# A change to a kernel

A Trainium2 kernel in Tile. Each change is traced through the code before it is run; then its result is given, and at the end why.

## The inputs

From the reference program:

~~~python
D_MODEL = 1024
BATCH = 1
SEQ = 256
DEPTH = 1
SB_HEADS = 8
SB_HEAD_DIM = 64
SB_WIDTH = SB_HEADS * SB_HEAD_DIM
DIFF_HEADS = 4
DIFF_HEAD_DIM = 64
DIFF_V_DIM = 2 * DIFF_HEAD_DIM
DIFF_QK_WIDTH = DIFF_HEADS * 2 * DIFF_HEAD_DIM
DIFF_V_WIDTH = DIFF_HEADS * DIFF_V_DIM
N_BRANCHES = 2
IN_WIDTH = 3 * SB_WIDTH + 2 * DIFF_QK_WIDTH + DIFF_V_WIDTH + N_BRANCHES * D_MODEL
Q_BLOCK = 128
N_EXPERTS = 32
TOP_K = 4
D_EXPERT = D_MODEL
SWIGLU_LIMIT = 7.0
SWIGLU_ALPHA = 1.702
RMS_EPS = 1e-6
N_MOD = 6
kernel_name = 'hybrid_sb_diffattn_moe_block'
_drawn_inputs = setup_inputs
def setup_inputs(seed: int = 0) -> dict:
    key = jax.random.key(seed)
    ks = jax.random.split(key, 24)
    D = D_MODEL
    L = DEPTH
    def nrm(k, shape, std):
        return jax.random.normal(k, shape, jnp.float32) * std
    return {
        'x': nrm(ks[0], (BATCH, SEQ, D), 1.0),
        'c': nrm(ks[1], (BATCH, D), 1.0),
        'w_mod': nrm(ks[2], (L, D, N_MOD * D), 0.5 * D ** -0.5),
        'b_mod': nrm(ks[3], (L, N_MOD * D), 0.01),
        'g_pre_mix': 1.0 + nrm(ks[4], (L, D), 0.05),
        'g_post_mix': 1.0 + nrm(ks[5], (L, D), 0.05),
        'w_in': nrm(ks[6], (L, D, IN_WIDTH), D ** -0.5),
        'lambda_q1': nrm(ks[7], (L, DIFF_HEAD_DIM), 0.1),
        'lambda_k1': nrm(ks[8], (L, DIFF_HEAD_DIM), 0.1),
        'lambda_q2': nrm(ks[9], (L, DIFF_HEAD_DIM), 0.1),
        'lambda_k2': nrm(ks[10], (L, DIFF_HEAD_DIM), 0.1),
        'g_subln': 1.0 + nrm(ks[11], (L, DIFF_V_DIM), 0.05),
        'w_branch_sb': nrm(ks[12], (L, SB_WIDTH, D), SB_WIDTH ** -0.5),
        'w_branch_diff': nrm(ks[13], (L, DIFF_V_WIDTH, D), DIFF_V_WIDTH ** -0.5),
        'w_out': nrm(ks[14], (L, D, D), D ** -0.5),
        'g_pre_ffn': 1.0 + nrm(ks[15], (L, D), 0.05),
        'g_post_ffn': 1.0 + nrm(ks[16], (L, D), 0.05),
        'w_router': nrm(ks[17], (L, D, N_EXPERTS), D ** -0.5),
        'b_router': nrm(ks[18], (L, N_EXPERTS), 0.01),
        'w_gate_up': nrm(ks[19], (L, N_EXPERTS, D, 2 * D_EXPERT), D ** -0.5),
        'b_gate_up': nrm(ks[20], (L, N_EXPERTS, 2 * D_EXPERT), 0.01),
        'w_down': nrm(ks[21], (L, N_EXPERTS, D_EXPERT, D), D_EXPERT ** -0.5),
        'b_down': nrm(ks[22], (L, N_EXPERTS, D), 0.01),
    }
def setup_inputs(seed=0):
    import zlib
    import numpy as np
    out = dict(_drawn_inputs(seed))
    spreads = {}
    factors = {'lambda_k1': 200.0,
     'lambda_q2': 8.0,
     'lambda_k2': 8.0,
     'g_post_ffn': 4.062,
     'b_router': 2.814,
     'b_gate_up': 8.0,
     'b_down': 8.0,
     'lambda_q1': 64.0}
    for name, (base, spread) in spreads.items():
        noise = np.random.default_rng([zlib.crc32(name.encode()), seed]).standard_normal(out[name].shape)
        drawn = base * np.exp(spread * noise) if base else spread * noise
        out[name] = __import__('jax').numpy.asarray(drawn.astype(out[name].dtype))
    for name, factor in factors.items():
        out[name] = (out[name] * factor).astype(out[name].dtype)
    return out
~~~

## The kernel

This version passes the check below. Parts that the changes do not touch are left out, as marked.

~~~python
from contextlib import ExitStack
import concourse.bass as bass
import concourse.tile as tile
from concourse import mybir
from concourse._compat import with_exitstack
FT = mybir.dt.float32
FR = mybir.dt.float32r
I32 = mybir.dt.int32
U32 = mybir.dt.uint32
AF = mybir.ActivationFunctionType
OP = mybir.AluOpType
AX = mybir.AxisListType
PSUM = bass.MemoryType.PSUM
D = 1024
S = 256
NK = D // 128
E = 32
TOPK = 4
EPS = 1e-6
LAM_INIT = 0.2
N_SPLIT = 2
EXP_LN = "natural_log_exp_and_others"
ENGINES = [mybir.EngineType.PE, mybir.EngineType.Activation, mybir.EngineType.DVE, mybir.EngineType.Pool]
FREE = (0, E - 1)
CHUNKS = ((64, 32), (96, 32), (128, 64), (192, 64))
class Slots:
    def __init__(self, nc):
        self.nc = nc
        self.items = []
        self.queue = {}
        self.gone = set()
        self.pools = {}
        self.tiles = {}
        self.parts = {}
        self.halves = {}
        self.behind = {}
        self.issued = 0
    def occupant(self, name, slot):
        self.queue.setdefault(slot, []).append(name)
    def add(self, src, shape, slot, pieces=1):
        self.items.append((src, shape, slot, pieces))
        self.occupant(len(self.items) - 1, slot)
        return len(self.items) - 1
    def ready(self, name, slot):
        q = self.queue[slot]
        at = q.index(name)
        return slot in self.pools and all(o in self.gone for o in q[:at])
    def pump(self):
        while self.issued < len(self.items):
            src, shape, slot, pieces = self.items[self.issued]
            if not self.ready(self.issued, slot):
                return
            t = self.pools[slot].tile([128] + list(shape), FT, name=f"w{slot}", tag=f"w{slot}")
            if not isinstance(src, list):
                src = [src[:, i * shape[0] // pieces:(i + 1) * shape[0] // pieces] for i in range(pieces)]
            n = shape[0] // len(src)
            parts = [(t[:, i * n:(i + 1) * n], part) for i, part in enumerate(src)]
            self.tiles[self.issued] = t
            self.parts[self.issued] = parts
            now = parts[:len(parts) // 2] if self.issued in self.halves else parts
            for i, at in self.halves.items():
                if at == self.issued:
                    now = now + self.parts[i][len(self.parts[i]) // 2:]
            for dst, part in now:
                self.nc.sync.dma_start(dst, part)
            for dst, part in self.behind.get(self.issued, ()):
                self.nc.sync.dma_start(dst, part)
            self.issued += 1
    def data(self, name, slot, shape, dt=FT):
        assert self.ready(name, slot), name
        return self.pools[slot].tile(shape, dt, name=name, tag=f"w{slot}")
    def again(self, i, slot):
        src, shape, _, _ = self.items[i]
        self.tiles[i] = self.pools[slot].tile([128] + list(shape), FT, name=f"w{slot}", tag=f"w{slot}")
        self.nc.gpsimd.dma_start(self.tiles[i], src)
    def done(self, *names):
        self.gone.update(names)
        self.pump()
    def get(self, i):
        return self.tiles[i]
@with_exitstack
def hybrid_layer(ctx: ExitStack, tc: tile.TileContext, x, c, w_mod, b_mod, g_pre_mix, g_post_mix,
# ... lines 83 to 87 left out
    W = Slots(nc)
    def rows_of(src, q, n):
        return src[q * n * 128:(q + 1) * n * 128].rearrange("(k p) f -> p k f", p=128)
    def pairs_of(src, q, n):
        return src[q * n * 128:(q + 1) * n * 128].rearrange("(p k) f -> p k f", k=n)
    def mod_item(g, q, slot, pieces=1):
        c0, width = MODS[g]
        n = 4096 // width
        i_mod.setdefault(g, []).append(W.add(rows_of(w_mod[0, :, c0:c0 + width], q, n), (n, width), slot, pieces))
    def win_item(g, slot, pieces=1):
        i_win.append(W.add(w_in[0, :, g * 512:(g + 1) * 512].rearrange("(k p) f -> p k f", p=128), (8, 512), slot,
                           pieces))
    MODS = {"g": (2048, 1024), "h": (3072, 1024), "s": (4096, 1024), "f": (5120, 1024)}
# ... lines 101 to 113 left out
    W.halves = {i: i_mod["a", 1][0] for i in i_win}
# ... lines 115 to 119 left out
    for name, slot in (("sb", 4), ("df", 5), ("gt", 6), ("yT", 7)):
# ... lines 121 to 126 left out
    def moe_slot():
        return order[(len(W.items) - i_moe) % len(order)]
# ... lines 129 to 135 left out
    early = ctx.enter_context(tc.tile_pool(name="early", bufs=1))
    for slot in range(8):
        W.pools[slot] = early
    keep = ctx.enter_context(tc.tile_pool(name="keep", bufs=1))
    small = ctx.enter_context(tc.tile_pool(name="small", bufs=2))
# ... lines 141 to 144 left out
    xt = tokens.enter_context(tc.tile_pool(name="tokens", bufs=1, side="right")).tile([128, 2, D], FT, name="xt")
# ... lines 146 to 162 left out
    def feature(k, base=0):
        at = base + k // 2 * 256 + k % 2
        return slice(at, at + 255, 2)
    ident = keep.tile([128, 128], FT, name="ident")
# ... lines 167 to 169 left out
    ones = keep.tile([128, 128], FT, name="ones")
    nc.vector.memset(ones, 1.0)
    eps = keep.tile([128, 1], FT, name="eps")
    nc.vector.memset(eps, EPS)
    iota = keep.tile([128, S], FT, name="iota")
    nc.gpsimd.iota(iota, pattern=[[1, S]], base=1, channel_multiplier=0, allow_small_or_imprecise_dtypes=True)
    cols = keep.tile([128, 89], FT, name="cols")
    modc = keep.tile([128, 48], FT, name="modc")
    af = keep.tile([128, NK], FT, name="af")
    bcol = keep.tile([128, E * 16], FT, name="bcol")
    br = keep.tile([128, E], FT, name="br")
    ggf = keep.tile([128, NK], FT, name="ggf")
    comb = keep.tile([128, 2, E], FT, name="comb")
    rank = keep.tile([128, 2, E], FT, name="rank")
    arm = keep.tile([1, E + 1], I32, name="arm")
    cnt = keep.tile([1, E], I32, name="cnt")
    rs = keep.tile([128, 2], FT, name="rs")
    m8 = keep.tile([128, 2, 8], FT, name="m8")
    oh = keep.tile([128, 2, TOPK, E], FT, name="oh")
    msk = keep.tile([128, 2, E], FT, name="msk")
    def col(name, n=NK):
        return cols[:, cuts[name]:cuts[name] + n]
    state_act = {}
    def rstd_of(ssum, n, name, w=1, more=None, out=None):
        r = small.tile([128, w], FT, name=name + "_r") if out is None else out
        bias = eps
        if more is not None:
            bias = small.tile([128, 1], FT, name="rb")
            nc.scalar.activation(bias, more, AF.Identity, bias=eps, scale=1.0 / n)
        nc.scalar.activation(r, ssum, AF.Ln, bias=bias, scale=1.0 / n)
        state_act["exp"] = nc.scalar.activation(r, r, AF.Exp, scale=-0.5)
        return r
    class Mod:
        def __init__(self, g, psp, sbp, mtag, ptag, stag):
            self.g, self.psp, self.sbp, self.ptag, self.stag = g, psp, sbp, ptag, stag
            self.c0, self.width = MODS[g]
            self.w = self.width // 4
            self.ps = psp.tile([128, self.w], FT, name="ps_mod", tag=mtag)
        def step(self, q):
            n = 4096 // self.width
            wt = W.get(i_mod[self.g][q])
            for kk in range(n):
                k = q * n + kk
                for s in range(4):
                    state_act["step"] = mm(self.ps[32 * s:32 * s + 32, :], cact[:, k, :],
                                           wt[:, kk, self.w * s:self.w * (s + 1)],
                                           start=(k == 0), stop=(k == NK - 1), skip_group_check=True)
            W.done(i_mod[self.g][q])
        def spread(self, k):
            wt = W.get(i_mod[self.g][k // 4])[:, k % 4, :]
            if k == 0:
                self.acc = self.sbp.tile([128, self.width], FT, name="mod_acc", tag="macc", bufs=1)
                nc.vector.tensor_scalar(self.acc, wt, sg[:, k:k + 1], None, op0=OP.mult)
            else:
                nc.vector.scalar_tensor_tensor(self.acc, wt, sg[:, k:k + 1], self.acc, op0=OP.mult, op1=OP.add)
            if k % 4 == 3:
                W.done(i_mod[self.g][k // 4])
        def gather_spread(self):
            for s in range(4):
                mm(self.ps[32 * s:32 * s + 32, :], ones[:, :32], self.acc[:, self.w * s:self.w * (s + 1)],
                   start=True, stop=True, skip_group_check=True)
            self.finish()
        def finish(self):
            rw = self.sbp.tile([128, self.w], FT, name="mod_rows", tag=self.stag)
            nc.vector.tensor_copy(rw, self.ps)
            nj = self.w // 128
            pt = self.psp.tile([128, nj, 128], FT, name="ps_modt", tag=self.ptag)
            for j in range(nj):
                at = feature(j) if self.g in ("h", "s") else slice(j * 128, (j + 1) * 128)
                state_act["mod"] = nc.tensor.transpose(pt[:, j, :], rw[:, at], ident)
            m0 = self.c0 // 128
            b0 = cuts["b_mod"] + m0
# ... lines 242 to 245 left out
    def mod(m):
        return modc[:, 8 * m:8 * m + 8]
    def bcast_row(dst, colt, psp, ptag, copy=nc.vector.tensor_copy):
        for h in range(2):
            pb = psp.tile([128, 4, 128], FT, name="ps_bc", tag=ptag)
            for j in range(4):
                k = 4 * h + j
                nc.tensor.transpose(pb[:, j, :], colt[:, k:k + 1].to_broadcast([128, 128]), ident)
            copy(dst[h], pb.rearrange("p a b -> p (a b)"))
    hx = ctx.enter_context(tc.tile_pool(name="hx", bufs=1))
    left = ExitStack()
    mq = left.enter_context(tc.tile_pool(name="mixl", bufs=1))
    dram = ctx.enter_context(tc.tile_pool(name="dram", bufs=1, space=bass.MemoryType.DRAM))
    x1_far = dram.tile([128, 2, D], FT, name="x1_far")
    def late_slot(slot):
        W.pools[slot] = ctx.enter_context(tc.tile_pool(name=f"late{slot}", bufs=1))
        W.pump()
    def close_left():
        left.close()
        late_slot(8)
    with tc.tile_pool(name="mix", bufs=1, side="right") as mp, \
            tc.tile_pool(name="work", bufs=3, side="right") as wk, \
            tc.tile_pool(name="psp", bufs=3, space=PSUM) as psp, tc.tile_pool(name="psa", bufs=4, space=PSUM) as psa, \
            tc.tile_pool(name="psm", bufs=1, space=PSUM) as psm:
        def proj_ps(shape, name):
            return psp.tile(shape, FT, name=name, tag="p")
        def att_ps(shape, name):
            return psa.tile(shape, FT, name=name, tag="a")
        def wk3(shape, name, dt=FT):
            return wk.tile(shape, dt, name=name, tag="tc", bufs=3)
        cact = mp.tile([128, NK, 32], FT, name="cact")
        wra = mp.tile([128, NK, E], FT, name="wra")
        cst = mp.tile([128, E], FT, name="cst")
        sumi = mp.tile([128, E], FT, name="sumi")
        nc.vector.tensor_reduce(sumi, ident.rearrange("p (s e) -> p e s", e=E), AX.X, OP.add)
        wr = mp.tile([128, NK, E], FT, name="wr")
        nuinc = mp.tile([128, 128], FT, name="nuinc")
# ... lines 283 to 285 left out
        ustr = mp.tile([128, 128], FT, name="ustr")
        nc.gpsimd.tensor_tensor(ustr, ones, nuinc, op=OP.add)
        nones = mp.tile([128, 128], FT, name="nones")
        nc.vector.memset(nones, -1.0)
        dist = mp.tile([128, 384], FT, name="dist")
# ... lines 291 to 297 left out
        lv = mp.tile([128, 4, 64], FT, name="lv")
        pc = proj_ps([128, NK], "ps_c")
        nc.tensor.transpose(pc, crow, ident[:8, :8])
        nc.vector.tensor_copy(cols[:, 0:8], pc)
        sg = mp.tile([128, NK], FT, name="sg")
        nc.scalar.activation(sg, col("c"), AF.Exp, scale=-1.0)
        nc.vector.tensor_scalar(sg, sg, 1.0, None, op0=OP.add)
        nc.vector.reciprocal(sg, sg)
        nc.vector.tensor_tensor(sg, sg, col("c"), op=OP.mult)
        nc.vector.tensor_copy(cact, sg[:, :, None].to_broadcast([128, NK, 32]))
        def make_cols():
            pc = proj_ps([128, 128], "ps_c")
            nc.tensor.transpose(pc[:, :81], rows, ident[:81, :81])
            nc.vector.tensor_copy(cols[:, 8:89], pc[:, :81])
            pc2 = proj_ps([128, 2, 12], "ps_c2")
            for j in range(2):
                nc.tensor.transpose(pc2[:, j, :], rows2[:, j:j + 255:2], ident[:12, :12])
            for i, n, at in ((0, 8, cuts["b_mod"] + 24), (8, 4, cuts["g_pre_ffn"])):
                nc.vector.tensor_copy(cols[:, at:at + 2 * n].rearrange("p (s j) -> p j s", j=2), pc2[:, :, i:i + n])
        y1 = first[:, 0:2, :]
        pys = []
        def make_y():
            for t in range(2):
                ss = small.tile([128, 1], FT, name="ss")
                nc.scalar.activation(y1[:, t, :], xt[:, t, :], AF.Square, accum_out=ss)
                r = rstd_of(ss, D, "rx")
                nc.vector.tensor_scalar(y1[:, t, :], xt[:, t, :], r, None, op0=OP.mult)
            for k2 in range(4):
                pys.append(att_ps([128, 2, S], "ps_y"))
# ... lines 327 to 332 left out
        am = mp.tile([128, NK], FT, name="am")
        hT = hx.tile([128, 2, NK, S], FR, name="hT", tag="hT")
        def mod_half(g, half, then=None):
            m = Mod((g, half), psm, wk, "m", "m", "tc")
            m.step(0)
            if then:
                with tc.issue_after(state_act["step"].ins):
                    then()
            m.finish()
        def make_h(half):
            ks = slice(4 * half, 4 * half + 4)
            nc.vector.scalar_tensor_tensor(am[:, ks], mod(1)[:, ks], 1.0, col("g_pre_mix")[:, ks], op0=OP.add,
                                           op1=OP.mult)
            for k in range(4 * half, 4 * half + 4):
                hx = wk3([128, S], "hx")
                nc.scalar.activation(hx, pys[k // 2][:, k % 2, :], AF.Identity, bias=mod(0)[:, k:k + 1],
                                     scale=am[:, k:k + 1])
                nc.vector.tensor_copy(hT[:, 0, k, :], hx)
                state_act["h"] = nc.vector.tensor_tensor(hT[:, 1, k, :], hx, hT[:, 0, k, :].bitcast(FT),
                                                         op=OP.subtract)
        def split(w):
            hi = mq.tile(list(w.shape), FR, name="whi", tag="wh", bufs=N_SPLIT)
            lo = mq.tile(list(w.shape), FR, name="wlo", tag="wl", bufs=N_SPLIT)
            nc.scalar.copy(hi, w)
            nc.vector.tensor_tensor(lo, w, hi.bitcast(FT), op=OP.subtract)
            return hi, lo
        def passes(w_pair, x_pair):
            return ((w_pair[0], x_pair[0]), (w_pair[0], x_pair[1]), (w_pair[1], x_pair[0]))
# ... lines 361 to 384 left out
        def next_quarter():
            split_ahead(N_SPLIT)
            return ready.pop(0)
# ... lines 388 to 402 left out
        def unit_V(g, q, dst):
# ... lines 404 to 406 left out
            for t in range(2):
# ... lines 408 to 413 left out
                if q == 3:
                    nc.scalar.copy(dst[:, t, :], ps)
        def to(dst, scale=None):
            def evac(f0, ps):
                if f0:
                    nc.vector.tensor_scalar(dst[:, f0:f0 + 2, :], ps, scale or 1.0, None, op0=OP.mult)
                else:
                    nc.scalar.activation(dst[:, f0:f0 + 2, :], ps, AF.Copy, scale=scale or 1.0)
            return evac
# ... lines 423 to 444 left out
        def diagonal(t):
            dg = t.rearrange("p (a b) -> p a b", b=128)[:, 0:3:2, :]
            nc.gpsimd.affine_select(out=dg, in_=dg, pattern=[[0, 2], [1, 128]], compare_op=OP.is_gt, fill=0.0,
                                    base=0, channel_multiplier=-1)
        def sb_z(hp):
# ... lines 450 to 457 left out
            for s in range(2):
                ab = wk.tile([128, 384], FT, name="ab", tag="ta", bufs=4)
# ... lines 460 to 462 left out
                rm = wk.tile([128, 384], FT, name="rm", tag="tb", bufs=2)
# ... lines 464 to 467 left out
        def sb_c(hp):
            pzs, rms = sbt[hp]
            aTs = []
            for pz, rm in zip(pzs, rms):
                mm(pz, nuinc, rm, start=False, stop=False, skip_group_check=True)
                mm(pz[:, 128:256], nones, rm[:, 256:384], start=False, stop=True, skip_group_check=True)
                aT = wk3([128, 384], "aT")
                nc.scalar.activation(aT, pz, AF.Exp)
                diagonal(aT)
                aTs.append(aT)
            sbt[hp] = aTs
# ... lines 479 to 492 left out
        lp = mp.tile([128, 2, 64], FT, name="lp")
        ls = mp.tile([128, 2], FT, name="ls")
        lam = mp.tile([128, 1], FT, name="lam")
        gsub = mp.tile([128, 1], FT, name="gsub")
        def find_lambda():
            with tc.issue_after(state_act["h"].ins):
                nc.vector.tensor_tensor(lp, lv[:, 0:4:2, :], lv[:, 1:4:2, :], op=OP.mult)
            nc.vector.tensor_reduce(ls, lp, AX.X, OP.add)
            nc.scalar.activation(ls, ls, AF.Exp)
            nc.vector.tensor_tensor(lam, ls[:, 0:1], ls[:, 1:2], op=OP.subtract)
            nc.vector.tensor_scalar(lam, lam, LAM_INIT, None, op0=OP.add)
            nc.vector.tensor_scalar(gsub, col("g_subln", 1), 1.0 - LAM_INIT, None, op0=OP.mult)
        dft = {}
        cut = (slice(0, 128), slice(128, 384))
        def df_z(h):
            qd, kd, _ = data["df"]
            slope = 2.0 ** (-2.0 * (h + 1))
            mx = small.tile([128, 2, 2], FT, name="mx")
            sm = small.tile([128, 2, 2], FT, name="sm")
# ... lines 512 to 517 left out
            for s in range(2):
                z = wk.tile([128, 384], FT, name="z", tag="ta", bufs=4)
# ... lines 520 to 533 left out
        def df_o(h):
# ... lines 535 to 539 left out
            wT = wk.tile([128, 384], FT, name="wT", tag="tb", bufs=2)
# ... lines 541 to 547 left out
            sd = small.tile([128, 2], FT, name="sd")
# ... lines 549 to 556 left out
        def df_t(h):
            od = dft[h]
            yd = data["yd"]
            pt = att_ps([128, S], "ps_ot")
            for qb in range(2):
                nc.tensor.transpose(pt[:, qb * 128:(qb + 1) * 128], od[:, qb, :], ident)
            nc.scalar.activation(yd[0][:, h, :], pt, AF.Copy, scale=gsub)
            nc.vector.scalar_tensor_tensor(yd[1][:, h, :], pt, gsub, yd[0][:, h, :].bitcast(FT), op0=OP.mult,
                                           op1=OP.subtract)
        mods = {}
        def mod_step(g, k):
            if k == 0:
                mods[g] = Mod(g, psm, wk, "m", "m", "tc")
            mods[g].spread(k)
        def mod_part(g, q):
            if q == 0:
                mods[g] = Mod(g, psm, wk, "m", "m", "tc")
            mods[g].step(q)
            if q == 1:
                mods[g].finish()
        def mod_end(g):
            mods[g].gather_spread()
        def preload_exp_ln():
            nc.scalar.preload_act_table_set(EXP_LN)
        def late_loads():
            with tc.issue_after(state_act["h"].ins):
                nc.gpsimd.dma_start(br, bass.AP(tensor=b_router.tensor, offset=b_router.offset, ap=[[0, 128], [1, E]]))
                nc.gpsimd.dma_start(wr.rearrange("p (q k) e -> p q (k e)", k=2),
                                    w_router[0].rearrange("(q p k) e -> p q (k e)", p=128, k=2))
                for i, src in enumerate((lambda_q1, lambda_k1, lambda_q2, lambda_k2)):
                    nc.gpsimd.dma_start(lv[:, i, :], bass.AP(tensor=src.tensor, offset=src.offset,
                                                             ap=[[0, 128], [1, 64]]))
        after = {}
# ... lines 590 to 595 left out
        before = {0: ((mod_half, "c", 0, make_cols), (make_y,), (mod_half, "a", 0), (make_h, 0)), 2: ((mod_half, "c", 1),),
                  3: ((mod_half, "a", 1),), 4: ((make_h, 1), (late_loads,))}
# ... lines 598 to 612 left out
        gtm = [wk.tile([128, 512], FT, name="gtm", tag="ta", bufs=4) for _ in range(2)]
        ggm = mp.tile([128, NK], FT, name="ggm")
# ... lines 615 to 629 left out
        mg = hx.tile([128, 2, NK, S], FR, name="mg", tag="hT")
# ... lines 631 to 646 left out
        W.done("gt", "yT")
        nc.vector.tensor_tensor(ggf, mod(5), col("g_post_ffn"), op=OP.mult)
        pso, pqs, xTs, tms, sss = {}, {}, {}, {}, {}
        pr = psm.tile([128, 2, E], FT, name="ps_r", tag="m")
        def out_unit(k2, h):
            if k2 == 0:
                for t in range(2):
                    pso[t, h] = att_ps([128, 512], "ps_out")
            wp = next_quarter()
            for t in range(2):
                for kk in range(2):
                    k = 2 * k2 + kk
                    for i, (w, a) in enumerate(passes(wp, (0, 1))):
                        mm(pso[t, h], mg[:, a, k, t * 128:(t + 1) * 128], w[:, kk, :],
                           start=(k == 0 and i == 0), stop=(k == NK - 1 and i == 2), skip_group_check=True)
        ss1 = small.tile([128, 2, 2], FT, name="ss1")
        ss2 = small.tile([128, 2, 2], FT, name="ss2")
        def out_half(t, h):
            if h == 0 and t:
                both = wk.tile([128, 2, 512], FT, name="tm2", tag="macc", bufs=1)
                tms[t, 0], tms[t, 1] = both[:, 0, :], both[:, 1, :]
            elif not t:
                tms[t, h] = wk.tile([128, 512], FT, name="tm", tag="ta", bufs=4)
            sq = wk3([128, 512], "sq")
            nc.scalar.activation(sq, pso[t, h], AF.Square, accum_out=ss1[:, h, t:t + 1])
            nc.vector.tensor_tensor(tms[t, h], pso[t, h], gtm[h], op=OP.mult)
        ro = [None, None]
        def new_x(t, h):
            hs = slice(h * 512, (h + 1) * 512)
            nc.vector.scalar_tensor_tensor(xt[:, t, hs], tms[t, h], ro[t], xt[:, t, hs], op0=OP.mult,
                                           op1=OP.add)
            nc.scalar.activation(pso[t, h], xt[:, t, hs], AF.Square, accum_out=ss2[:, h, t:t + 1])
        def route_T(t, h):
            px = proj_ps([128, 4, 128], "ps_x1")
            for j in range(4):
                k = 4 * h + j
                nc.tensor.transpose(px[:, j, :], xt[:, t, feature(k)], ident)
            xTs[t, h] = wk3([128, 4, 128], "xT")
            if h:
                nc.scalar.copy(xTs[t, h], px)
            else:
                nc.vector.tensor_copy(xTs[t, h], px)
        def route_mm(t, h):
            if h == 0:
                pqs[t] = att_ps([128, 128], "ps_q")
            for s in range(4):
                mm(pqs[t][32 * s:32 * s + 32, :], wra[:, 4 * h + s, :], xTs[t, h][:, s, :], start=(h == 0),
                   stop=(h == 1), skip_group_check=True)
        top = {}
        def route_top(t):
            if t == 0:
                top["lg"] = wk3([128, 2, E], "lg")
                top["ix"] = small.tile([128, 2, 8], U32, name="ix")
            lgs, ix = top["lg"], top["ix"]
            lq = wk3([128, 128], "lq")
            nc.vector.tensor_copy(lq, pqs[t])
            pl = att_ps([128, E], "ps_l")
            mm(pl, lq, sumi, start=True, stop=True)
            nc.vector.scalar_tensor_tensor(lgs[:, t], pl, rs[:, t:t + 1], cst, op0=OP.mult, op1=OP.add)
            nc.vector.max(m8[:, t, :], lgs[:, t])
            nc.vector.max_index(ix[:, t], m8[:, t, :], lgs[:, t])
        def route_rank():
            ixf = small.tile([128, 2, TOPK], FT, name="ixf")
            nc.vector.tensor_scalar(ixf, top["ix"][:, :, :TOPK], 1.0, None, op0=OP.add)
            nc.vector.tensor_tensor(oh.rearrange("p t j e -> p (t j) e"),
                                    iota[:, None, :E].to_broadcast([128, 2 * TOPK, E]),
                                    ixf.rearrange("p t j -> p (t j)")[:, :, None].to_broadcast([128, 2 * TOPK, E]),
                                    op=OP.is_equal)
            state_act["msk"] = nc.vector.tensor_reduce(msk, oh.rearrange("p t j e -> p t e j"), AX.X, OP.add)
            mm(pr.rearrange("p t e -> p (t e)"), ustr, msk.rearrange("p t e -> p (t e)"), start=True, stop=False,
               skip_group_check=True)
            mm(pr[:, 1, :], ones, msk[:, 0, :], start=False, stop=True, skip_group_check=True)
            nc.vector.scalar_tensor_tensor(rank, pr, 1.0, msk, op0=OP.add, op1=OP.mult)
        def normed(t, h, part):
            hs = slice(h * 512, (h + 1) * 512)
            x = xt[:, t, hs].rearrange("p (m j) -> p j m", j=2)
            hi, lo = (xn[:, t, a, hs].rearrange("p (j m) -> p j m", j=2) for a in range(2))
            if part == 0:
                nc.scalar.activation(hi, x, AF.Copy, scale=rs[:, t:t + 1])
            else:
                nc.vector.scalar_tensor_tensor(lo, x, rs[:, t:t + 1], hi.bitcast(FT), op0=OP.mult, op1=OP.subtract)
        for k2 in range(4):
            for h in range(2):
# ... lines 730 to 733 left out
                        if h:
                            ro[t] = rstd_of(ss1[:, 1, t:t + 1], D, "ro", more=ss1[:, 0, t:t + 1])
        close_left()
        for t in range(2):
            for h in range(2):
                new_x(t, h)
            nc.scalar.dma_start(x1_far[:, t, :], xt[:, t, :])
            rstd_of(ss2[:, 1, t:t + 1], D, "rs", more=ss2[:, 0, t:t + 1], out=rs[:, t:t + 1])
        for t in range(2):
            for h in range(2):
                route_T(t, h)
        xn = hx.tile([128, 2, 2, D], FR, name="xn", tag="hT")
        for t in range(2):
# ... lines 747 to 755 left out
        route_rank()
        with tc.issue_after(state_act["msk"].ins):
            for t in range(2):
                normed(t, 1, 1)
# ... lines 760 to 762 left out
    pairs = ctx.enter_context(tc.tile_pool(name="pairs", bufs=1, side="right"))
    mk = ctx.enter_context(tc.tile_pool(name="moe", bufs=1, side="right"))
    wk = ctx.enter_context(tc.tile_pool(name="ework", bufs=1, side="right"))
    aov = mk.tile([128, 256], FT, name="aov")
    rp = mk
    bd = wk.tile([2 * E, 512], FT, name="bd", tag="st_e")
    for h in range(2):
        nc.gpsimd.dma_start(bd[h * E:(h + 1) * E, :], b_down[0, :, h * 512:(h + 1) * 512])
    psy = ctx.enter_context(tc.tile_pool(name="psy", bufs=1, space=PSUM))
    pst = ctx.enter_context(tc.tile_pool(name="pst", bufs=2, space=PSUM))
    yps = [[psy.tile([128, 512], FT, name=f"y{t}{h}") for h in range(2)] for t in range(2)]
    def counts():
        pn = pst.tile([1, E], FT, name="ps_n", tag="t")
        for t in range(2):
            mm(pn, ones[:, 0:1], msk[:, t, :], start=(t == 0), stop=(t == 1))
        cf = wk.tile([1, 3, E + 2], FT, name="cf", tag="so")
        nc.vector.memset(cf, 0.0)
        nc.vector.tensor_copy(cnt, pn)
        nc.vector.tensor_scalar(cf[:, 0, 2:E], pn[:, 1:E - 1], 64.0, None, op0=OP.is_gt)
        nc.vector.scalar_tensor_tensor(cf[:, 1, 0:E], cf[:, 0, 0:E], 2.0, cf[:, 0, 1:E + 1], op0=OP.mult, op1=OP.add)
        nc.vector.tensor_scalar(cf[:, 2, 0:E], pn, 96.0, 4.0, op0=OP.is_gt, op1=OP.mult)
        for e in FREE:
            nc.vector.tensor_scalar(cf[:, 2, e:e + 1], pn[:, e:e + 1], 64.0, 4.0, op0=OP.is_gt, op1=OP.mult)
        nc.vector.tensor_reduce(cf[:, 1, E:E + 1], cf[:, 2, 0:E], AX.X, OP.max)
        nc.vector.tensor_tensor(cf[:, 1, E - 1:E], cf[:, 1, E - 1:E], cf[:, 1, E:E + 1], op=OP.add)
        nc.vector.tensor_copy(arm, cf[:, 1, 0:E + 1])
    def weights():
        pw = rp.tile([128, 2, TOPK], FT, name="pw")
        ng = rp.tile([128, 2], FT, name="ng")
        nc.vector.tensor_scalar(ng, m8[:, :, 0], -1.0, None, op0=OP.mult)
        sm4 = rp.tile([128, 2], FT, name="sm4")
        for t in range(2):
            nc.scalar.activation(pw[:, t, :], m8[:, t, :TOPK], AF.Exp, bias=ng[:, t:t + 1], accum_out=sm4[:, t:t + 1])
        nc.vector.reciprocal(sm4, sm4)
        nc.vector.tensor_tensor(pw, pw, sm4[:, :, None].to_broadcast([128, 2, TOPK]), op=OP.mult)
        for t in range(2):
            nc.vector.tensor_tensor(oh[:, t], oh[:, t], pw[:, t, :, None].to_broadcast([128, TOPK, E]), op=OP.mult)
            nc.vector.tensor_reduce(comb[:, t, :], oh[:, t].rearrange("p j e -> p e j"), AX.X, OP.add)
    psg = ctx.enter_context(tc.tile_pool(name="psg", bufs=1, space=PSUM))
    def modulated(dst, src, k):
        if k % 2:
            nc.scalar.activation(dst, src, AF.Identity, bias=bf[:, k:k + 1], scale=af[:, k:k + 1])
        else:
            nc.vector.tensor_scalar(dst, src, af[:, k:k + 1], bf[:, k:k + 1], op0=OP.mult, op1=OP.add)
    def sorted_feature(k):
        at = k // 4 * 512 + k % 2 * 256 + k % 4 // 2 * 128
        return slice(at, at + 128)
    def gather(experts, s0, C, tag, between=None):
        n = len(experts)
        e0 = experts[0]
        p = wk.tile([128, 2, n, C], FR, name="p", tag="p" if n > 1 else "pwt")
# ... lines 814 to 816 left out
        xe = wk.tile([128, NK, n, C], FT, name="xe", tag=tag)
        w = 2 if n * C > 128 or between else 4
        for k0 in range(0, NK, w):
            px = pst.tile([128, w, n * C], FT, name="ps_x", tag="t")
            for j in range(w):
                for t in range(2):
                    for a in range(2):
                        mm(px[:, j, :], xn[:, t, a, sorted_feature(k0 + j)], p[:, t].rearrange("p a b -> p (a b)"),
                           start=(t == 0 and a == 0), stop=(t == 1 and a == 1))
            for j in range(w):
                k = k0 + j
                modulated(xe[:, k].rearrange("p a b -> p (a b)"), px[:, j, :], k)
            if between and k0:
                between(xe, range(k0 - w, k0))
        return xe
    def scatter_rows(e, s0, tag, C):
        n = 128 // C
        pw = wk.tile([128, 2, n, C], FT, name="pwt", tag="pwt")
        for t in range(2):
            nc.vector.tensor_scalar(pw[:, t], iota[:, None, s0:s0 + C].to_broadcast([128, n, C]),
                                    rank[:, t, e:e + 1], comb[:, t, e:e + 1], op0=OP.is_equal, op1=OP.mult)
        pp = pst.tile([128, S], FT, name="ps_s", tag="t")
        for t in range(2):
            nc.tensor.transpose(pp[:, t * 128:(t + 1) * 128], pw[:, t].rearrange("p a b -> p (a b)"), ident)
        st = wk.tile([128, S], FT, name="st_e", tag=tag)
        nc.scalar.copy(st, pp)
        return st
    def gu_banks(n=2):
        return [psg.tile([128, 512], FT, name="ps_g", tag=f"g{b}") for b in range(n)]
    def up_mm(e, C, xe, release=False, pg=None, ks=range(NK)):
        n = 128 // C
        nb = 4 // n
        if pg is None:
            pg = gu_banks(nb)
        for k in ks:
            wt = W.get(i_gu[e][k // 2])
            for b in range(nb):
                for s in range(n):
                    c0 = s * nb * 512 + b * 512
                    last = mm(pg[b][s * C:(s + 1) * C, :], xe[:, k, :], wt[:, k % 2, c0:c0 + 512],
                              start=(k == 0), stop=(k == NK - 1), skip_group_check=True)
                    if k == ks[0]:
                        state_act["up"] = last
                    state_act["up_end"] = last
            if release and k % 2:
                W.done(i_gu[e][k // 2])
        return pg
    def up_out(pg, b, tag, bufs):
        gu = wk.tile([128, 512], FT, name="gu", tag=tag, bufs=bufs)
        if b % 2:
            nc.vector.tensor_copy(gu, pg[b])
        else:
            nc.scalar.copy(gu, pg[b])
        return gu
    def up_act(e, C, b, gu, act):
        pt = pst.tile([128, 4, 128], FT, name="ps_t", tag="t")
        for j in range(4):
            nc.tensor.transpose(pt[:, j, :], gu[:, j:j + 509:4], ident)
        gate = wk.tile([128, 4, 64], FT, name="gate", tag="gate")
        up = wk.tile([128, 4, 64], FT, name="up", tag="up")
        sig = act[:, 4 * b:4 * b + 4, :]
        for m, dst in enumerate((gate, up)):
            b0 = e * 16 + 8 * m
            if C == 64:
                nc.vector.tensor_tensor(dst, pt[:, :, 64 * m:64 * m + 64],
                                        bcol[:, b0 + 4 * b:b0 + 4 * b + 4, None].to_broadcast([128, 4, 64]),
                                        op=OP.add)
            else:
                bias = bcol[:, b0:b0 + 8].rearrange("p (s j) -> p j s", j=4)
                nc.vector.tensor_tensor(dst.rearrange("p j (s c) -> p j s c", c=C),
                                        pt[:, :, 64 * m:64 * m + 64].rearrange("p j (s c) -> p j s c", c=C),
                                        bias[:, :, :, None].to_broadcast([128, 4, 2, C]), op=OP.add)
        nc.vector.tensor_scalar(gate, gate, 7.0, None, op0=OP.min)
        state_act["sig"] = nc.scalar.activation(sig, gate, AF.Sigmoid, scale=1.702)
        nc.vector.tensor_scalar(up, up, 7.0, -7.0, op0=OP.min, op1=OP.max)
        nc.vector.scalar_tensor_tensor(up, up, 1.0, gate, op0=OP.add, op1=OP.mult)
        nc.vector.tensor_tensor(sig, sig, up, op=OP.mult)
    def down_32(e, act, tag):
        pd = pst.tile([128, 512], FT, name="ps_d", tag="t")
        for k in range(NK):
            wt = W.get(i_dn[e][k // 4])
            a = act[:, k % 4, (k // 4) * 32:(k // 4) * 32 + 32]
            for h in range(2):
                c0 = 64 * h + 32 * (k % 2)
                mm(pd[c0:c0 + 32, :], a, wt[:, k % 4, h * 512:(h + 1) * 512], start=(k < 2), stop=(k >= NK - 2),
                   skip_group_check=True)
        dn = wk.tile([128, 512], FT, name="dn", tag=tag)
        nc.vector.tensor_copy(dn, pd)
        return dn
    def down_mm(e, C, act, first=0, release=False, then=None):
# ... lines 907 to 909 left out
        else:
            pds = [pst.tile([128, 512], FT, name="ps_d", tag="t")] * 2
# ... lines 912 to 923 left out
    def down_64(e, act):
        dn = wk.tile([128, 512], FT, name="dn", tag="guo")
        nc.vector.tensor_copy(dn, down_mm(e, 64, act)[0])
        return dn
    def down(e, release=True, then=None):
        pds = down_mm(e, 64, acts[e], e % 2, release, then)
        if e % 2 == 0:
            dns[e // 2] = pairs.tile([128, 2, 2, 512], FR, name="dn2", tag="dn")
        for h in range(2):
            rows = slice(64 * (h ^ (e % 2)), 64 * (h ^ (e % 2)) + 64)
            hi, lo = (dns[e // 2][rows, h, a, :] for a in range(2))
            weight = wsl[e // 2][rows, h:h + 1]
            state_act["down"] = nc.scalar.activation(hi, pds[h][rows, :], AF.Copy, scale=weight)
            nc.vector.scalar_tensor_tensor(lo, pds[h][rows, :], weight, hi.bitcast(FT), op0=OP.mult, op1=OP.subtract)
    def scatter_pair(e):
        pw = wk.tile([128, 2, 3, 64], FT, name="pw2", tag="pwt")
        for t in range(2):
            for i in range(3):
                nc.vector.tensor_scalar(pw[:, t, i], iota[:, 0:64], rank[:, t, e + i % 2:e + i % 2 + 1],
                                        comb[:, t, e + i % 2:e + i % 2 + 1], op0=OP.is_equal, op1=OP.mult)
        pp = pst.tile([128, 2, S], FT, name="ps_s", tag="t")
        for h in range(2):
            for t in range(2):
                nc.tensor.transpose(pp[:, h, t * 128:(t + 1) * 128],
                                    pw[:, t, h:h + 2].rearrange("p a b -> p (a b)"), ident)
        sts[e // 2] = wk.tile([128, 2, S], FR, name="st2", tag="st_e")
        wsl[e // 2] = wk.tile([128, 2], FT, name="wsl", tag="wsl", bufs=2)
        nc.vector.tensor_reduce(wsl[e // 2], pp, AX.X, OP.add)
        nc.vector.tensor_scalar(sts[e // 2], pp, 0.0, None, op0=OP.is_gt)
    def add_pair(p):
        for t in range(2):
            for h in range(2):
                for a in range(2):
                    mm(yps[t][h], sts[p][:, h, t * 128:(t + 1) * 128], dns[p][:, h, a, :],
                       start=False, stop=False, skip_group_check=True)
    def more_scatter(e, i, a):
        s0, C = CHUNKS[i]
        st = scatter_rows(e, s0, "so", C)
        scatter(down_64(e, a) if C == 64 else down_32(e, a, "guo"), st)
    def scatter(dn, st):
        for t in range(2):
            for h in range(2):
                mm(yps[t][h], st[64 * h:64 * h + 64, t * 128:(t + 1) * 128], dn[64 * h:64 * h + 64, :],
                   start=False, stop=False, skip_group_check=True)
    def scatter_bias():
        c2 = wk.tile([128, 2, 2, E], FT, name="c2", tag="pwt")
        nc.vector.tensor_copy(c2, comb[:, :, None, :].to_broadcast([128, 2, 2, E]))
        pct = pst.tile([2 * E, S], FT, name="ps_ct", tag="t")
        for t in range(2):
            nc.tensor.transpose(pct[:, t * 128:(t + 1) * 128], c2[:, t].rearrange("p a e -> p (a e)"), ident)
        ct = wk.tile([2 * E, S], FT, name="ct", tag="so")
        nc.vector.tensor_copy(ct, pct)
        for t in range(2):
            for h in range(2):
                mm(yps[t][h], ct[h * E:(h + 1) * E, t * 128:(t + 1) * 128], bd[h * E:(h + 1) * E, :], start=True,
                   stop=False, skip_group_check=True)
    ov = aov.rearrange("p (j m) -> p j m", m=64)
    def more_down(e):
        s0, C = CHUNKS[0]
        scatter(down_32(e, ov, "guo"), scatter_rows(e, s0, "so", C))
    def more_up(e):
        s0, C = CHUNKS[0]
        for bank in gu_banks():
            nc.tensor.transpose(bank[:, :128], ident, ident)
        xo = gather([e], s0, C, "xo")[:, :, 0, :]
        pg = up_mm(e, C, xo, pg=[pst.tile([128, 512], FT, name="ps_go", tag="t")])
        up_act(e, C, 0, up_out(pg, 0, "guo", 1), ov)
    def load(t, j):
        return nc.values_load(t[0:1, j:j + 1], engines=ENGINES, min_val=0, max_val=S)
    def rest(e, i):
        s0, C = CHUNKS[i]
        with tc.If(load(cnt, e) > s0):
            xo = gather([e], s0, C, "xo")[:, :, 0, :]
            pg = [pst.tile([128, 512], FT, name="ps_go", tag="t") for _ in range(C // 32)]
            for half in range(2):
                for q in range(2):
                    W.again(i_gu[e][2 * half + q], free_slots[q])
                up_mm(e, C, xo, False, pg, range(4 * half, 4 * half + 4))
            for q in range(2):
                W.again(i_dn[e][q], free_slots[q])
            a = wk.tile([128, C // 8, 64], FT, name="ao", tag="xo")
            for b in range(C // 32):
                up_act(e, C, b, up_out(pg, b, "guo", 1), a)
            st = scatter_rows(e, s0, "so", C)
            scatter(down_64(e, a) if C == 64 else down_32(e, a, "guo"), st)
            if i + 1 < len(CHUNKS):
                rest(e, i + 1)
    def hint(j):
        tc.mark_branch_hint_location(f"more{j}", "LikelyTaken", ENGINES[:1])
    def more(j):
        with tc.If(load(arm, j) > 0, label=f"more{j}"):
            if j > 1:
                with tc.If(load(cnt, j - 1) > 64):
                    more_down(j - 1)
            if j < E - 1:
                with tc.If(load(cnt, j) > 64):
                    more_up(j)
            else:
                for bank in gu_banks():
                    nc.tensor.transpose(bank[:, :128], ident, ident)
                with tc.If(load(arm, E) > 0):
                    streamed = dict(W.tiles)
                    for e in range(E):
                        rest(e, int(e not in FREE))
                    W.tiles = streamed
    last_slots = [W.items[k][2] for k in i_gu[E - 1]]
    free_slots = [W.items[k][2] for k in i_dn[E - 3]]
    quads, gus, acts, sts, wsl, dns = {}, {}, {}, {}, {}, {}
    def gather_quad(j, between=None):
        quads[j // 4] = gather([j, j + 1, j + 2, j + 3], 0, 64, "xe", between)
    def activate(j, b):
        if b == 0:
            acts[j] = wk.tile([128, 8, 64], FT, name="act", tag="act", bufs=2)
        up_act(j, 64, b, gus[j][b], acts[j])
    pgs = []
    def first_up(xe, ks):
        if ks[0] == 0:
            pgs[:] = gu_banks()
        up_mm(0, 64, xe[:, :, 0, :], True, pgs, ks)
    for j in range(E):
        if j == 0:
            gather_quad(0, first_up)
        else:
            if j == 1:
                scatter_bias()
            more(j)
        xe = quads[j // 4][:, :, j % 4, :]
        pg = up_mm(j, 64, xe, True) if j else up_mm(0, 64, xe, True, pgs, range(NK - 2, NK))
        gus[j] = [up_out(pg, b, "gu", 2) for b in range(2)]
        if j < E - 1:
            with tc.issue_after(state_act["up"].ins):
                hint(j + 1)
        if j % 2 and j >= 3:
            with tc.issue_after(state_act["up_end"].ins):
                add_pair((j - 3) // 2)
        if j % 4 == 3 and j < E - 1:
            gather_quad(j + 1)
        if j == E - 1:
            last = W.pools[free_slots[0]].tile([128, 3, D], FT, name="last", tag=f"w{free_slots[0]}")
            x1 = last[:, 0:2, :]
            nc.sync.dma_start(x1, x1_far)
            gtf = last[:, 2, :].rearrange("p (h f) -> p h f", h=2)
            bcast_row([gtf[:, h, :] for h in range(2)], ggf, pst, "t", nc.scalar.copy)
        if j == 0:
            counts()
            weights()
        elif j % 2:
            scatter_pair(j - 1)
        if j:
            down(j - 1, then=lambda b: activate(j, b))
        else:
            for b in range(2):
                activate(0, b)
    with tc.issue_after(state_act["down"].ins), tc.issue_after(state_act["sig"].ins):
        nc.scalar.preload_act_table_set(EXP_LN)
    down(E - 1)
    add_pair((E - 1) // 2)
    for t in range(2):
        ss = small.tile([128, 2], FT, name="sso")
        tmp, sq = (W.pools[i].tile([128, 2, 512], FT, name="fin", tag=f"w{i}") for i in last_slots[2 * t:2 * t + 2])
        for h in range(2):
            nc.scalar.activation(sq[:, h, :], yps[t][h], AF.Square, accum_out=ss[:, h:h + 1])
            nc.vector.tensor_tensor(tmp[:, h, :], yps[t][h], gtf[:, h, :], op=OP.mult)
        r = rstd_of(ss[:, 1:2], D, "rz", more=ss[:, 0:1])
        for h in range(2):
            hs = slice(h * 512, (h + 1) * 512)
            nc.vector.scalar_tensor_tensor(tmp[:, h, :], tmp[:, h, :], r, x1[:, t, hs], op0=OP.mult, op1=OP.add)
            eng = nc.sync if h else nc.scalar
            eng.dma_start(out[0, t * 128:(t + 1) * 128, hs], tmp[:, h, :])
_INS = ['x', 'c', 'w_mod', 'b_mod', 'g_pre_mix', 'g_post_mix', 'w_in', 'lambda_q1', 'lambda_k1', 'lambda_q2',
        'lambda_k2', 'g_subln', 'w_branch_sb', 'w_branch_diff', 'w_out', 'g_pre_ffn', 'g_post_ffn', 'w_router',
        'b_router', 'w_gate_up', 'b_gate_up', 'w_down', 'b_down']
_OUTS = [((1, S, D), 'float32')]
def kernel(**inputs):
# ... lines 1098 to 1104 left out
    for name in _INS:
        a = _np.ascontiguousarray(inputs[name])
        arrays[f"in_{name}_dram"] = a
        args.append(nc.dram_tensor(f"in_{name}_dram", a.shape, _mybir.dt.from_np(a.dtype), kind="ExternalInput").ap())
    for i, (shape, dtype) in enumerate(_OUTS):
        dt = _mybir.dt.from_np(_np.dtype(dtype))
        args.append(nc.dram_tensor(f"out_{i}_dram", shape, dt, kind="ExternalOutput").ap())
    with _tile.TileContext(nc) as tc:
        hybrid_layer(tc, *args)
    r = _run(nc, [arrays], core_ids=[0])
# ... lines 1115 to 1117 left out
~~~

## The check

Each version is built for the chip and then run in the instruction-level simulator with its race detector on. The run must end, and the outputs must be finite and agree with the reference within bounds. A version can fail by a data race, a semaphore race, a deadlock, NaN or inf, wrong values, a read of memory that it has not written, or a refusal by the build. The simulator fills memory that was never written with NaN and refuses most reads of bytes that still belong to an earlier tile. Tile gives a tile its slot at its first write; tiles of one tag take their slots in the order in which the code first writes them, while other ready work may be reordered; a deadlock over slots is found when the kernel is built.

## Change 1, to the kernel above

~~~diff
--- before.py
+++ after.py
@@ -255,8 +255,6 @@
     hx = ctx.enter_context(tc.tile_pool(name="hx", bufs=1))
     left = ExitStack()
     mq = left.enter_context(tc.tile_pool(name="mixl", bufs=1))
-    dram = ctx.enter_context(tc.tile_pool(name="dram", bufs=1, space=bass.MemoryType.DRAM))
-    x1_far = dram.tile([128, 2, D], FT, name="x1_far")
     def late_slot(slot):
         W.pools[slot] = ctx.enter_context(tc.tile_pool(name=f"late{slot}", bufs=1))
         W.pump()
@@ -737,7 +735,6 @@
         for t in range(2):
             for h in range(2):
                 new_x(t, h)
-            nc.scalar.dma_start(x1_far[:, t, :], xt[:, t, :])
             rstd_of(ss2[:, 1, t:t + 1], D, "rs", more=ss2[:, 0, t:t + 1], out=rs[:, t:t + 1])
         for t in range(2):
             for h in range(2):
@@ -1035,6 +1032,24 @@
         if b == 0:
             acts[j] = wk.tile([128, 8, 64], FT, name="act", tag="act", bufs=2)
         up_act(j, 64, b, gus[j][b], acts[j])
+    final = {}
+    def before_last():
+        add_pair((E - 4) // 2)
+        last = W.pools[free_slots[0]].tile([128, 3, D], FT, name="last", tag=f"w{free_slots[0]}")
+        final["x1"] = last[:, 0:2, :]
+        final["gtf"] = last[:, 2, :].rearrange("p (h f) -> p h f", h=2)
+        bcast_row([final["gtf"][:, h, :] for h in range(2)], ggf, pst, "t", nc.scalar.copy)
+        scatter_pair(E - 2)
+    def residual():
+        inv = small.tile([128, 2], FT, name="inv")
+        nc.vector.reciprocal(inv, rs)
+        for t in range(2):
+            for h in range(2):
+                hs = slice(h * 512, (h + 1) * 512)
+                hi, lo = (xn[:, t, a, hs].rearrange("p (j m) -> p m j", j=2).bitcast(FT) for a in range(2))
+                x1 = final["x1"][:, t, hs].rearrange("p (m j) -> p m j", j=2)
+                nc.scalar.activation(x1, hi, AF.Copy, scale=inv[:, t:t + 1])
+                nc.vector.scalar_tensor_tensor(x1, lo, inv[:, t:t + 1], x1, op0=OP.mult, op1=OP.add)
     pgs = []
     def first_up(xe, ks):
         if ks[0] == 0:
@@ -1046,6 +1061,8 @@
         else:
             if j == 1:
                 scatter_bias()
+            if j == E - 1:
+                before_last()
             more(j)
         xe = quads[j // 4][:, :, j % 4, :]
         pg = up_mm(j, 64, xe, True) if j else up_mm(0, 64, xe, True, pgs, range(NK - 2, NK))
@@ -1053,21 +1070,17 @@
         if j < E - 1:
             with tc.issue_after(state_act["up"].ins):
                 hint(j + 1)
-        if j % 2 and j >= 3:
+        if j % 2 and 3 <= j < E - 1:
             with tc.issue_after(state_act["up_end"].ins):
                 add_pair((j - 3) // 2)
         if j % 4 == 3 and j < E - 1:
             gather_quad(j + 1)
         if j == E - 1:
-            last = W.pools[free_slots[0]].tile([128, 3, D], FT, name="last", tag=f"w{free_slots[0]}")
-            x1 = last[:, 0:2, :]
-            nc.sync.dma_start(x1, x1_far)
-            gtf = last[:, 2, :].rearrange("p (h f) -> p h f", h=2)
-            bcast_row([gtf[:, h, :] for h in range(2)], ggf, pst, "t", nc.scalar.copy)
+            residual()
         if j == 0:
             counts()
             weights()
-        elif j % 2:
+        elif j % 2 and j < E - 1:
             scatter_pair(j - 1)
         if j:
             down(j - 1, then=lambda b: activate(j, b))
@@ -1083,11 +1096,11 @@
         tmp, sq = (W.pools[i].tile([128, 2, 512], FT, name="fin", tag=f"w{i}") for i in last_slots[2 * t:2 * t + 2])
         for h in range(2):
             nc.scalar.activation(sq[:, h, :], yps[t][h], AF.Square, accum_out=ss[:, h:h + 1])
-            nc.vector.tensor_tensor(tmp[:, h, :], yps[t][h], gtf[:, h, :], op=OP.mult)
+            nc.vector.tensor_tensor(tmp[:, h, :], yps[t][h], final["gtf"][:, h, :], op=OP.mult)
         r = rstd_of(ss[:, 1:2], D, "rz", more=ss[:, 0:1])
         for h in range(2):
             hs = slice(h * 512, (h + 1) * 512)
-            nc.vector.scalar_tensor_tensor(tmp[:, h, :], tmp[:, h, :], r, x1[:, t, hs], op0=OP.mult, op1=OP.add)
+            nc.vector.scalar_tensor_tensor(tmp[:, h, :], tmp[:, h, :], r, final["x1"][:, t, hs], op0=OP.mult, op1=OP.add)
             eng = nc.sync if h else nc.scalar
             eng.dma_start(out[0, t * 128:(t + 1) * 128, hs], tmp[:, h, :])
 _INS = ['x', 'c', 'w_mod', 'b_mod', 'g_pre_mix', 'g_post_mix', 'w_in', 'lambda_q1', 'lambda_k1', 'lambda_q2',
~~~

### Trace

1. The diff, hunk by hunk.
   - Setup: the DRAM pool `dram` and tile `x1_far` go.
   - After `new_x`: the ACT-queue store of `xt[:, t, :]` to `x1_far` goes.
   - New dict `final` and new `before_last()`: `add_pair(14)`, tile `last` [128, 3, 1024] under tag `w{free_slots[0]}`, `bcast_row` into its third row (PSUM tag `t`), and `scatter_pair(30)` (tags `pwt`, `t`, `st_e`, `wsl`).
   - New `residual()`: tile `inv` [128, 2] in `small`; reads `rs` and `xn`, writes `last[:, 0:2, :]`.
   - Loop head: `before_last()` is called at j = 31, ahead of `more(31)`.
   - Loop body: `add_pair` and `scatter_pair` are skipped at j = 31; the old allocation of `last`, its load and its broadcast give way to `residual()`.
   - Tail: `gtf` and `x1` become `final["gtf"]` and `final["x1"]`.

2. Removed DRAM round trip. The only reader of `x1_far` was `nc.sync.dma_start(x1, x1_far)`, which goes too. No name is left dangling. `xt` keeps other readers, among them `route_T`, `normed`, and the squares in `new_x`.

3. Values in `residual`. `normed` writes `hi` as rs·x rounded to FR and `lo` as rs·x − hi, so (hi + lo)/rs restores x up to fp32 rounding. Is the permutation undone? In `normed`, element (j, m) of `xn[:, t, a, hs]`, flat j·256 + m, holds x at flat 2m + j. In `residual`, `"p (j m) -> p m j"` with j=2 walks the same flat source, and the target is `"p (m j) -> p m j"` with flat 2m + j. The two agree. The first operation writes x1 = hi·inv and the second adds lo·inv in place, ordered through the tile dependency.

4. Legality and writers in `residual`. `rs` [128, 2] is filled by `rstd_of(... out=rs[:, t:t + 1])` for both t, and the reciprocal is on VectorE. `xn` is in pool `hx`, which stays open for the whole kernel, and no later tile of tag `hT` is printed. A [128, 1] scale on an activation and a [P, 1] scalar on VectorE are ordinary operands according to the Trainium skill's pages on those engines. All operands are in SBUF and start at partition 0. `inv` adds 32 bytes per buffer.

5. Order of `add_pair(14)` and `scatter_pair(30)`. (E − 4)//2 = 14, and the old call at j = 31 was (31 − 3)//2 = 14. `dns[14]` is written by `down(28)` at j = 29 and `down(29)` at j = 30, both before `before_last`. `sts[14]` was made at j = 29 by `scatter_pair(28)`. The `st_e` tag has one slot; `add_pair(14)`, the reader of `sts[14]`, is traced before `scatter_pair(30)` writes `sts[15]`. Its slot can be freed.

6. Does holding `sts[15]` over `more(31)` block anything inside? The optional code's `scatter_rows(e, s0, "so", C)` uses tag `so`, not `st_e`. `pw2` in tag `pwt` is finished after its transposes, before the `If`, so `gather`'s `p` and the `pwt` tile can follow. `wsl` has two buffers, for pairs 14 and 15. The `ps_bc` and `ps_s` tiles of tag `t` are read out before the `If`. None of these remains held across the block by anything that the block itself needs.

7. Slot of `last`. `free_slots = [W.items[k][2] for k in i_dn[E - 3]]` names the slots of expert 29's down weights. `down(29)` runs at j = 30 with `release=True`, so the old occupant can be free before `before_last` at j = 31. The size is 3·1024·4 = 12288 bytes against 16384 for a weight tile, so it fits.

8. When does `last` take the slot? Its first write is the copy in `bcast_row([final["gtf"][:, h, :] ...], ggf, pst, "t", nc.scalar.copy)`, inside `before_last`, traced ahead of `more(31)`. Its later accesses are the `residual()` writes after `up_mm(31)`, then `tensor_tensor(tmp..., final["gtf"]...)` and the reads of `final["x1"]` in the closing loop. The tile therefore stays live from before `more(31)` until the end of the kernel.

9. Does anything between those points want the same tag? At j = 31, `more` takes its else branch (E − 1 is not below E − 1) and builds `with tc.If(load(arm, E) > 0):` with `rest(e, int(e not in FREE))` for e = 0..31. Each `rest` runs `W.again(i_gu[e][2 * half + q], free_slots[q])` for q = 0, 1. `again` makes `self.pools[slot].tile(..., tag=f"w{slot}")` and fills it by `gpsimd.dma_start`. For q = 0 that is pool `W.pools[free_slots[0]]`, tag `w{free_slots[0]}`: the very pool and tag of `last`.

10. Is there a second buffer? The pools are `early` (bufs=1) or `late{slot}` (bufs=1), and the tile call gives no bufs. The tag has one slot. Trip e = 0, half = 0, q = 0: the `again` tile is first written inside the `If` and needs the slot of `last`. `last` is released only after all its accessors, and those include `residual()` and the final reads, which follow the `If` in the trace.

11. Can the scheduler move those accesses ahead of the `If`? The final reads of `final["gtf"]` multiply `yps`, and `yps` is accumulated inside the block by `scatter(...)` in `rest` and afterwards by `add_pair(15)`. They depend on the block's own matmuls. The block in turn cannot be placed without the slot. An `If` is scheduled as one unit, so no part of it can be interleaved with the outside code. The wait is circular: block → slot → release of `last` → final reads → `yps` → block.

12. Does a branch that is never taken at run time avoid it? Slots are assigned to every traced instruction at build, and the loop over e is unrolled in Python whatever `arm` holds. The old order was safe because `last` was first written after `more(31)`, when all the `again` tiles of that tag were already finished. The cycle is therefore met while the kernel is being built.

13. Remaining places. The closing tiles use `last_slots`, the slots of expert 31's gate-up weights, which are released by `up_mm(31, ..., True)`; the change leaves them alone. The accumulation into `yps` keeps start=False and only moves earlier than `more(31)`, still after `scatter_bias` at j = 1. No fault is found there.

14. Weighing. The arithmetic of the residual, the operand rules and the moved pair work hold. The deciding fault is `last` occupying the single slot of tag `w{free_slots[0]}` across the optional block whose `W.again` calls need it. It does not depend on data or on schedule. The forecast is a deadlock over slots, reported by the build.

Verdict before the run: it deadlocks (chance of passing: 4 in 100).

### Result

The version deadlocked.

~~~text
DeadlockException: Deadlock detected!
Tile w4_11754 (needed by I-11629, BassTileConditionalBlock from kernel.py::1011) is waiting for a slot of tag 'w4' (without tag= or offset=, a tile's tag is its name) of pool 'early' (bufs=1); all of that tag's slots are held by last_11587.
If the tiles on a line above must be live at the same time, raise bufs= for their tag or give some of them another tag.
  line 1125, in kernel: with _tile.TileContext(nc) as tc:
~~~

## Trying a fix

Steps 9 to 11 found this. The message's `w4_11754` is the tile that `W.again` requests inside the conditional block `I-11629`; the holder `last_11587` was first written by `before_last()`. `free_slots[0]` is thus 4, in pool `early` with bufs=1. `last` must be first written after `more(31)`.

~~~diff
--- before.py
+++ after.py
@@ -1036,10 +1036,10 @@
     def before_last():
         add_pair((E - 4) // 2)
+        scatter_pair(E - 2)
+    def residual():
         last = W.pools[free_slots[0]].tile([128, 3, D], FT, name="last", tag=f"w{free_slots[0]}")
         final["x1"] = last[:, 0:2, :]
         final["gtf"] = last[:, 2, :].rearrange("p (h f) -> p h f", h=2)
         bcast_row([final["gtf"][:, h, :] for h in range(2)], ggf, pst, "t", nc.scalar.copy)
-        scatter_pair(E - 2)
-    def residual():
         inv = small.tile([128, 2], FT, name="inv")
         nc.vector.reciprocal(inv, rs)
~~~

`residual()` runs after `more(31)` and `up_mm(31)`, so every `again` tile of tag `w4` precedes `last`, as in the passing kernel. The rebuilt residual and the early `add_pair(14)` and `scatter_pair(30)` stay. `sts[15]` and `wsl[15]` still cross the block, but nothing printed inside asks for `st_e` or `wsl`. What remains open is a fault hidden by the deadlock, such as space for `inv` or the rounding of the rebuilt residual; both look small. Chance of passing: 88 in 100.

The patched version passed the check.

The build and the simulator pass, so the circular wait is gone; the patched version was not run on a chip. It cures the fault. It gives up the broadcast ahead of `more(31)`, while `residual()`, `add_pair(14)` and `scatter_pair(30)` stay as changed. The cause's "must be first written after `more(31)`" is too strong: a tag with its own space would also break the cycle, if it fitted. No other printed place needs mending.

## Why change 1 failed

The rule is that a tile keeps its slot from its first write until its last accessor, and that a conditional block is scheduled as one unit. It comes from the message together with Tile's stated slot rules. A tile that spans such a block must not hold the one slot that the block itself requests.

Before the change, `last` was first written after `more(31)`, so the block's `W.again` tiles came first in the tag's order.

On a chip. The build stops while the instructions are being ordered, so no program exists and nothing reaches a chip.

The trace in hindsight. Steps 8 to 11 decided it, and they hold: first write before `more(31)`, the same tag in `W.again`, one slot, and last reads after the block. Step 12 rightly placed the failure at the build.

Step 7 took the release of expert 29's down weights from `release=True`, whose effect lies in the left-out part of `down_mm`; the message shows `last` did hold the slot. No second fault was named, and none appeared. The patched version keeps `residual()` and the early `add_pair` and `scatter_pair`, so those doubts close for the check.

To carry over. When a tile's first write moves ahead of a conditional block, check every tile the block requests, including in branches rarely taken, for the same pool and tag, and whether the moved tile's last read comes after the block.
